# A change to a kernel

A Trainium2 kernel in Tile. Each change is traced through the code before it is run; then its result is given, and at the end why.

## The inputs

From the reference program:

~~~python
D_MODEL = 1024
BATCH = 1
SEQ = 1024
DEPTH = 2
N_MIXERS = 2
EXPAND = 2
D_INNER = EXPAND * D_MODEL
POOL_WINDOWS = (2, 4, 8, 16)
N_POOL_GROUPS = len(POOL_WINDOWS)
POOL_GROUP_DIM = D_INNER // N_POOL_GROUPS
SB_HEADS = 16
SB_QK_DIM = 64
SB_V_DIM = D_INNER // SB_HEADS
SB_QK_WIDTH = SB_HEADS * SB_QK_DIM
Q_BLOCK = 128
RMS_EPS = 1e-6
N_POOL_LAYERS = (DEPTH + 1) // 2
N_SB_LAYERS = DEPTH // 2
kernel_name = "hybrid_pool_stickbreaking_trunk"
_drawn_inputs = setup_inputs
def setup_inputs(seed: int = 0) -> dict:
    key = jax.random.key(seed)
    ks = jax.random.split(key, 10)
    f32 = jnp.float32
    x = jax.random.normal(ks[0], (BATCH, SEQ, D_MODEL), f32)
    norm_g = 1.0 + 0.02 * jax.random.normal(ks[1], (DEPTH, D_MODEL), f32)
    pool_w_in = jax.random.normal(ks[2], (N_POOL_LAYERS, D_MODEL, 2 * D_INNER), f32) * D_MODEL ** -0.5
    pool_w = jax.random.normal(ks[3], (N_POOL_LAYERS, N_POOL_GROUPS, POOL_GROUP_DIM, POOL_GROUP_DIM), f32) * POOL_GROUP_DIM ** -0.5
    pool_scale = 1.0 + 0.02 * jax.random.normal(ks[4], (N_POOL_LAYERS, D_INNER), f32)
    pool_w_out = jax.random.normal(ks[5], (N_POOL_LAYERS, D_INNER, D_MODEL), f32) * D_INNER ** -0.5
    sb_w_in = jax.random.normal(ks[6], (N_SB_LAYERS, D_MODEL, 2 * SB_QK_WIDTH + 2 * D_INNER), f32) * D_MODEL ** -0.5
    sb_w_out = jax.random.normal(ks[7], (N_SB_LAYERS, D_INNER, D_MODEL), f32) * D_INNER ** -0.5
    norm_f = 1.0 + 0.02 * jax.random.normal(ks[8], (D_MODEL,), f32)
    return {"x": x, "norm_g": norm_g, "pool_w_in": pool_w_in, "pool_w": pool_w,
            "pool_scale": pool_scale, "pool_w_out": pool_w_out, "sb_w_in": sb_w_in,
            "sb_w_out": sb_w_out, "norm_f": norm_f}
def setup_inputs(seed=0):
    import zlib
    import numpy as np
    out = dict(_drawn_inputs(seed))
    spreads = {}
    factors = {'norm_g': 3.125, 'pool_scale': 5.804, 'norm_f': 2.996}
    for name, (base, spread) in spreads.items():
        noise = np.random.default_rng([zlib.crc32(name.encode()), seed]).standard_normal(out[name].shape)
        drawn = base * np.exp(spread * noise) if base else spread * noise
        out[name] = __import__('jax').numpy.asarray(drawn.astype(out[name].dtype))
    for name, factor in factors.items():
        out[name] = (out[name] * factor).astype(out[name].dtype)
    return out
~~~

## The kernel

This version passes the check below.

~~~python
import math
from contextlib import ExitStack
import concourse.bass as bass
import concourse.tile as tile
from concourse import mybir
from concourse.masks import make_identity
from concourse._compat import with_exitstack
F32 = mybir.dt.float32
F32R = mybir.dt.float32r
AF = mybir.ActivationFunctionType
ALU = mybir.AluOpType
PSUM = bass.MemoryType.PSUM
P = 128
S = 1024
D = 1024
DI = 2048
NT = S // P
NK = D // P
NH = 16
DK = 64
WINDOWS = (2, 4, 8, 16)
EPS = 1e-6
ZSCALE = 1.0 / math.sqrt(DK)
@with_exitstack
def trunk(ctx, tc, x, g, pw, pg, psc, pwo, sqk, sv, sz, swo, nf, out):
    nc = tc.nc
    act = nc.scalar.activation
    const = ctx.enter_context(tc.tile_pool(name="const", bufs=1))
    resid = ctx.enter_context(tc.tile_pool(name="resid", bufs=1))
    wraw = ctx.enter_context(tc.tile_pool(name="wraw", bufs=2))
    wspl = ctx.enter_context(tc.tile_pool(name="wspl", bufs=5))
    small = ctx.enter_context(tc.tile_pool(name="small", bufs=4))
    ps_d = ctx.enter_context(tc.tile_pool(name="ps_d", bufs=3, space=PSUM))
    ps_q = ctx.enter_context(tc.tile_pool(name="ps_q", bufs=2, space=PSUM))
    ps_t = ctx.enter_context(tc.tile_pool(name="ps_t", bufs=2, space=PSUM))
    ps_o = ctx.enter_context(tc.tile_pool(name="ps_o", bufs=1, space=PSUM))
    h = resid.tile([P, NT, D], F32, name="h")
    uh = resid.tile([P, NK, S], F32R, name="uh")
    ul = resid.tile([P, NK, S], F32R, name="ul")
    xv = x.rearrange("(t p) c -> t p c", p=P)
    for t in range(NT):
        nc.sync.dma_start(h[:, t, :], xv[t])
    g_sb = const.tile([P, 2 * NK], F32, name="g_sb")
    nc.scalar.dma_start(g_sb, g)
    sc_sb = const.tile([P, DI // P], F32, name="sc_sb")
    nc.scalar.dma_start(sc_sb, psc)
    ident = const.tile([P, P], F32, name="ident")
    make_identity(nc, ident)
    mhalf = const.tile([P, 1], F32, name="mhalf")
    nc.gpsimd.memset(mhalf, -0.5)
    ratio = {}
    for w in WINDOWS:
        r = const.tile([P, w - 1], F32, name=f"ratio{w}")
        for j in range(w - 1):
            nc.gpsimd.memset(r[:, j:j + 1], w / (w - 1 - j))
        ratio[w] = r
    def mm3(ps, lh, ll, rh, rl, start, stop):
        nc.tensor.matmul(ps, lhsT=lh, rhs=rh, start=start, stop=False)
        nc.tensor.matmul(ps, lhsT=lh, rhs=rl, start=False, stop=False)
        nc.tensor.matmul(ps, lhsT=ll, rhs=rh, start=False, stop=stop)
    def load_w(*srcs):
        tiles = []
        for src in srcs:
            n = src.shape[-1]
            raw = wraw.tile([P, D], F32, name="w_raw")
            nc.sync.dma_start(raw[:, :n], src)
            for c in range(0, n, 512):
                wh = wspl.tile([P, 512], F32R, name="w_hi")
                wl = wspl.tile([P, 512], F32R, name="w_lo")
                act(wh, raw[:, c:c + 512], AF.Copy)
                nc.vector.tensor_tensor(wl, raw[:, c:c + 512], wh, ALU.subtract)
                tiles.append((wh, wl))
        return tiles
    def rstd_of(t):
        ssq = small.tile([P, 2], F32, name="ssq")
        for n in range(2):
            junk = ps_q.tile([P, 512], F32, name="pq")
            act(junk, h[:, t, n * 512:n * 512 + 512], AF.Square, accum_out=ssq[:, n:n + 1])
        sm = small.tile([P, 1], F32, name="sm")
        nc.vector.tensor_tensor(sm, ssq[:, 0:1], ssq[:, 1:2], ALU.add)
        ms = small.tile([P, 1], F32, name="ms")
        nc.vector.tensor_scalar(ms, sm, 1.0 / D, EPS, ALU.mult, ALU.add)
        rs = small.tile([P, 1], F32, name="rs")
        nc.gpsimd.tensor_tensor(rs, ms, mhalf, ALU.pow)
        return rs
    def normed(t, xt):
        rs = rstd_of(t)
        nc.vector.tensor_scalar_mul(xt, h[:, t, :], rs)
    def transposed(layer, half, xn):
        for k in range(NK):
            tp = ps_t.tile([P, 512], F32, name="pt")
            for j in range(4):
                nc.tensor.transpose(tp[:, j * P:(j + 1) * P], xn[j][:, k * P:(k + 1) * P], ident)
            gc = g_sb[:, layer * NK + k:layer * NK + k + 1]
            cs = slice(half * 512, half * 512 + 512)
            act(uh[:, k, cs], tp, AF.Copy, scale=gc)
            nc.vector.scalar_tensor_tensor(
                ul[:, k, cs], in0=tp, scalar=gc, in1=uh[:, k, cs], op0=ALU.mult, op1=ALU.subtract)
    def proj_ch(w2, half):
        ps = ps_d.tile([P, 512], F32, name="pd")
        cs = slice(half * 512, half * 512 + 512)
        for k in range(NK):
            wh, wl = w2[k // 4]
            ks = slice(k % 4 * P, k % 4 * P + P)
            mm3(ps, wh[:, ks], wl[:, ks], uh[:, k, cs], ul[:, k, cs], k == 0, k == NK - 1)
        return ps
    def gate(w2, half, t):
        ps = proj_ch(w2, half)
        act(t, ps, AF.Sigmoid)
        nc.vector.tensor_tensor(t, ps, t, ALU.mult)
    def out_proj(ys, w4, t):
        for n in range(2):
            po = ps_d.tile([P, 512], F32, name="pd")
            for i, (yh, yl) in enumerate(ys):
                wh, wl = w4[2 * i + n]
                mm3(po, yh, yl, wh, wl, i == 0, i == 1)
            cs = slice(n * 512, n * 512 + 512)
            nc.vector.tensor_tensor(h[:, t, cs], po, h[:, t, cs], ALU.add)
    with tc.tile_pool(name="l0", bufs=2) as l0:
        def xn_tile(t):
            return l0.tile([P, S + 16], F32, name="xb" if t % 2 else "wsum")[:, :D]
        def xb_block(gi, c, w2, pooled):
            w = WINDOWS[gi]
            xb = l0.tile([P, S + 16], F32, name="xb")
            nc.gpsimd.memset(xb[:, S:], 0.0)
            for half in range(2):
                ps = proj_ch(w2, half)
                act(xb[:, half * 512:half * 512 + 512], ps, AF.Copy)
            cur, d = xb, 1
            while d < w:
                nxt = l0.tile([P, S + 16], F32, name="wsum")
                n = S + 16 - 2 * d + 1 if 2 * d < w else S
                n = min(n, S + 16 - d)
                nc.vector.tensor_tensor(nxt[:, :n], cur[:, :n], cur[:, d:d + n], ALU.add)
                cur, d = nxt, 2 * d
            nc.vector.tensor_tensor(cur[:, S - w + 1:S], cur[:, S - w + 1:S], ratio[w], ALU.mult)
            nc.vector.scalar_tensor_tensor(
                cur[:, :S], in0=cur[:, :S], scalar=1.0 / w, in1=xb[:, :S], op0=ALU.mult, op1=ALU.subtract)
            act(pooled[0][:, c, :], cur[:, :S], AF.Copy)
            nc.vector.tensor_tensor(pooled[1][:, c, :], cur[:, :S], pooled[0][:, c, :], ALU.subtract)
        def mixed(gi, o, pooled, t0):
            kb = gi * 4 + o
            (gh, gl), = load_w(pg[kb])
            yh = l0.tile([P, S], F32R, name="y_h", bufs=4)
            yl = l0.tile([P, S], F32R, name="y_l", bufs=4)
            for half in range(2):
                cs = slice(half * 512, half * 512 + 512)
                ps = ps_d.tile([P, 512], F32, name="pd")
                for i in range(4):
                    ks = slice(i * P, (i + 1) * P)
                    mm3(ps, gh[:, ks], gl[:, ks], pooled[0][:, i, cs], pooled[1][:, i, cs], i == 0, i == 3)
                nc.vector.scalar_tensor_tensor(
                    t0[:, cs], in0=ps, scalar=sc_sb[:, kb:kb + 1], in1=t0[:, cs], op0=ALU.mult, op1=ALU.mult)
                act(yh[:, cs], t0[:, cs], AF.Copy)
                nc.vector.tensor_tensor(yl[:, cs], t0[:, cs], yh[:, cs], ALU.subtract)
            return yh, yl
        def y_of(ys, t):
            ts_ = slice(t * P, (t + 1) * P)
            return [(yh[:, ts_], yl[:, ts_]) for yh, yl in ys]
        for half in range(2):
            xn = []
            for t in range(4 * half, 4 * half + 4):
                xn.append(xn_tile(t))
                normed(t, xn[-1])
            transposed(0, half, xn)
        late = None
        for gi in range(len(WINDOWS)):
            pooled = [l0.tile([P, 4, S], F32R, name=f"pooled_{i}", bufs=1) for i in range(2)]
            for c in range(4):
                xb_block(gi, c, load_w(pw[gi * 4 + c]), pooled)
                if late and c == 0:
                    late()
            ys = []
            for o in range(4):
                w2 = load_w(pw[16 + gi * 4 + o])
                t0 = l0.tile([P, S], F32, name="t0")
                for half in range(2):
                    gate(w2, half, t0[:, half * 512:half * 512 + 512])
                if o == 2:
                    late()
                ys.append(mixed(gi, o, pooled, t0))
                if o % 2:
                    def late(ys=ys[-2:], kb=gi * 4 + o - 1, ts_=range(NT)):
                        w4 = load_w(pwo[kb], pwo[kb + 1])
                        for t in ts_:
                            out_proj(y_of(ys, t), w4, t)
        w4 = load_w(pwo[14], pwo[15])
        for half in (1, 0):
            xn = []
            for t in range(4 * half, 4 * half + 4):
                out_proj(y_of(ys[-2:], t), w4, t)
                xn.append(xn_tile(t))
                normed(t, xn[-1])
            transposed(1, half, xn)
    with tc.tile_pool(name="l1", bufs=1) as l1:
        NPAIR = NH // 2
        qk, vt, gt, yt = {}, {}, {}, {}
        def qk_item(head):
            w2 = load_w(sqk[head])
            yield
            for half in (1, 0):
                ps = ps_d.tile([P, 512], F32, name="pd")
                cs = slice(half * 512, half * 512 + 512)
                for k in range(NK):
                    wh, wl = w2[k // 4]
                    ks = slice(k % 4 * P, k % 4 * P + P)
                    mm3(ps, wh[:, ks], wl[:, ks], uh[:, k, cs], ul[:, k, cs], k == 0, k == NK - 1)
                    if k % 2 and k < NK - 1:
                        yield
                q2 = l1.tile([P, 512], F32R, name="q2", bufs=4)
                kh = l1.tile([P, 512], F32R, name="kh", bufs=4)
                kl = l1.tile([P, 512], F32R, name="kl", bufs=4)
                act(kh[64:], ps[64:], AF.Copy)
                nc.vector.tensor_tensor(kl[64:], ps[64:], kh[64:], ALU.subtract)
                act(q2[:64], ps[:64], AF.Copy)
                nc.vector.tensor_tensor(q2[64:], ps[:64], q2[:64], ALU.subtract)
                nc.sync.dma_start(kh[:64].bitcast(F32), kh[64:].bitcast(F32))
                nc.sync.dma_start(kl[:64].bitcast(F32), kl[64:].bitcast(F32))
                qk[head, half] = (q2, kh, kl)
                yield
        def z_item(head):
            w2 = load_w(sz[head])
            yield
            for half in (1, 0):
                ps = ps_d.tile([P, 512], F32, name="pd")
                cs = slice(half * 512, half * 512 + 512)
                for k in range(NK):
                    wh, wl = w2[k // 4]
                    ks = slice(k % 4 * P, k % 4 * P + P)
                    mm3(ps, wh[:, ks], wl[:, ks], uh[:, k, cs], ul[:, k, cs], k == 0, k == NK - 1)
                    if k % 2 and k < NK - 1:
                        yield
                t1 = l1.tile([P, 512], F32, name="t1", bufs=4)
                act(t1, ps, AF.Sigmoid)
                nc.vector.tensor_tensor(t1, ps, t1, ALU.mult)
                gt[head, half] = t1
                yield
        v_w = {}
        def v_item(pr, pieces):
            if pr not in v_w:
                v_w[pr] = load_w(sv[2 * pr], sv[2 * pr + 1])
                yield
            for m in pieces:
                ps = ps_d.tile([P, 512], F32, name="pd")
                for tt in range(2):
                    ts_ = slice((2 * m + tt) * P, (2 * m + tt + 1) * P)
                    pv = ps[:, tt * 256:(tt + 1) * 256]
                    for k in range(NK):
                        wh, wl = v_w[pr][k // 2]
                        ks = slice(k % 2 * 256, k % 2 * 256 + 256)
                        mm3(pv, uh[:, k, ts_], ul[:, k, ts_], wh[:, ks], wl[:, ks], k == 0, k == NK - 1)
                        if k == 3 or (k == 7 and tt == 0):
                            yield
                vh = l1.tile([P, 2, 256], F32R, name="v_h", bufs=6)
                vl = l1.tile([P, 2, 256], F32R, name="v_l", bufs=6)
                pv = ps.rearrange("p (t c) -> p t c", t=2)
                act(vh, pv, AF.Copy)
                nc.vector.tensor_tensor(vl, pv, vh, ALU.subtract)
                vt[pr, m] = (vh, vl)
                yield
        o_w = {}
        def out_item(pr, pieces, last=False):
            if pr not in o_w:
                o_w[pr] = load_w(swo[2 * pr], swo[2 * pr + 1])
                yield
            for m in pieces:
                for tt in range(2):
                    ts_ = slice(tt * P, (tt + 1) * P)
                    ys = [(yt[2 * pr + a, m][0][:, ts_], yt[2 * pr + a, m][1][:, ts_]) for a in range(2)]
                    out_proj(ys, o_w[pr], 2 * m + tt)
                    if last:
                        finish(2 * m + tt)
                    yield
        nfb = []
        ov = out.rearrange("(t p) c -> t p c", p=P)
        def finish(t):
            if not nfb:
                b = wraw.tile([P, D], F32, name="w_raw")
                nc.sync.dma_start(b, nf.broadcast_to([P, D]))
                nfb.append(b)
            rs = rstd_of(t)
            nc.vector.scalar_tensor_tensor(
                h[:, t, :], in0=h[:, t, :], scalar=rs, in1=nfb[0], op0=ALU.mult, op1=ALU.mult)
            nc.sync.dma_start(ov[t], h[:, t, :])
        def groups(p):
            return [range(2 * p, 4), range(4, 8)] if p < 2 else [range(2 * p, 8)]
        class Slot:
            def __init__(self, head, p, gi, ks):
                self.head, self.p, self.gi, self.ks = head, p, gi, ks
                self.first, self.last = gi == 0, gi == len(groups(p)) - 1
                self.a = [None, None]
        carry = {}
        acc = {}
        def scores(s, r):
            i = 2 * s.p + r
            q2 = qk[s.head, i // 4][0]
            _, kh, kl = qk[s.head, s.ks[0] // 4]
            b0 = max(i, s.ks[0])
            n = (s.ks[-1] + 1 - b0) * P
            m = max(n, 256)
            k1 = (s.ks[-1] % 4 + 1) * P
            ql = q2[:, i % 4 * P:i % 4 * P + P]
            ps = ps_q.tile([P, 512], F32, name="pq")
            nc.tensor.matmul(ps[:, :m], lhsT=ql, rhs=kh[:, k1 - m:k1], start=True, stop=False)
            nc.tensor.matmul(ps[:, :m], lhsT=ql, rhs=kl[:, k1 - m:k1], start=False, stop=True)
            pz = ps[:, m - n:m]
            om = l1.tile([P, 513], F32, name="om", bufs=4)
            nc.gpsimd.memset(om[:, 0:1], 1.0)
            act(om[:, 1:1 + n], pz, AF.Sigmoid, scale=-ZSCALE)
            act(pz, pz, AF.Sigmoid, scale=ZSCALE)
            if s.first:
                nc.gpsimd.affine_select(
                    out=om[:, 1:1 + P], in_=om[:, 1:1 + P], pattern=[[1, P]], base=0,
                    channel_multiplier=-1, compare_op=ALU.is_gt, fill=1.0)
            nc.vector.tensor_tensor_scan(
                out=om[:, :1 + n], data0=om[:, :1 + n], data1=om[:, :1 + n],
                initial=1.0 if s.first else carry[r], op0=ALU.mult, op1=ALU.bypass)
            carry[r] = om[:, n:n + 1]
            nc.vector.tensor_tensor(om[:, :n], pz, om[:, :n], ALU.mult)
            if s.first:
                nc.gpsimd.affine_select(
                    out=om[:, :P], in_=om[:, :P], pattern=[[1, P]], base=0,
                    channel_multiplier=-1, compare_op=ALU.is_gt, fill=0.0)
            s.a[r] = (om, b0)
        def turned(s, jp):
            j0 = s.ks[2 * jp]
            tp = ps_t.tile([P, 512], F32, name="pt")
            cut = j0 < s.a[1][1]
            for c, (r, j) in enumerate(((0, j0), (0, j0 + 1), (1, j0 + 1), (1, j0))):
                om, b0 = s.a[r]
                if j >= b0:
                    nc.tensor.transpose(tp[:, c * P:(c + 1) * P], om[:, (j - b0) * P:(j - b0 + 1) * P], ident)
            ah = l1.tile([P, 512], F32R, name="at_h", bufs=3)
            al = l1.tile([P, 512], F32R, name="at_l", bufs=3)
            n = 512
            if cut:
                n = 384
                nc.gpsimd.memset(ah[:, n:].bitcast(F32), 0.0)
                nc.gpsimd.memset(al[:, n:].bitcast(F32), 0.0)
            act(ah[:, :n], tp[:, :n], AF.Copy)
            nc.vector.tensor_tensor(al[:, :n], tp[:, :n], ah[:, :n], ALU.subtract)
            return ah, al
        def weighed(s, jp, ah, al):
            pr, a = divmod(s.head, 2)
            if s.first and jp == 0:
                acc["po"] = ps_o.tile([P, 256], F32, name="po")
            po = acc["po"]
            end = s.last and 2 * jp + 2 == len(s.ks)
            vh, vl = vt[pr, s.ks[2 * jp] // 2]
            vs = slice(a * P, (a + 1) * P)
            def cols(t, j):
                if j:
                    return t[:, P:3 * P]
                return t.rearrange("p (c q) -> p c q", q=P)[:, 0:4:3, :]
            for j in range(2):
                mm3(po, vh[:, j, vs], vl[:, j, vs], cols(ah, j), cols(al, j),
                    s.first and jp == 0 and j == 0, end and j == 1)
            if end:
                t1 = gt[s.head, s.p // 2][:, s.p % 2 * 256:s.p % 2 * 256 + 256]
                nc.vector.tensor_tensor(t1, po, t1, ALU.mult)
                yh = l1.tile([P, 256], F32R, name="y_h", bufs=9)
                yl = l1.tile([P, 256], F32R, name="y_l", bufs=9)
                act(yh, t1, AF.Copy)
                nc.vector.tensor_tensor(yl, t1, yh, ALU.subtract)
                yt[s.head, s.p] = (yh, yl)
        order = []
        for pr in range(NPAIR):
            nxt = pr + 1
            a_list = [(("v", pr, 0), v_item(pr, (1, 0)))]
            if pr:
                a_list += [(("o", pr - 1), out_item(pr - 1, (3, 2, 1, 0)))]
            a_list += [(("q", 2 * pr + 1), qk_item(2 * pr + 1)), (("z", 2 * pr + 1), z_item(2 * pr + 1))]
            b_list = []
            if nxt < NPAIR:
                b_list = [(("q", 2 * nxt), qk_item(2 * nxt)), (("z", 2 * nxt), z_item(2 * nxt)),
                          (("v", nxt, 1), v_item(nxt, (3, 2)))]
            order += [a_list, b_list]
        head0 = [(("q", 0), qk_item(0)), (("z", 0), z_item(0)), (("v", 0, 1), v_item(0, (3, 2)))]
        QUANTA = {"q": 9, "z": 9, "v": 9, "o": 9}
        queue = []
        done = set()
        def dense():
            while queue:
                key, gen = queue[0]
                try:
                    next(gen)
                    return True
                except StopIteration:
                    done.add(key)
                    queue.pop(0)
            return False
        def need(key):
            while key not in done:
                assert queue
                dense()
        queue += head0
        while dense():
            pass
        slots = []
        for head in range(NH):
            ps_ = (3, 2, 1, 0)
            for p in ps_:
                for gi, ks in enumerate(groups(p)):
                    slots.append(Slot(head, p, gi, ks))
        def needs(s):
            pr = s.head // 2
            need(("q", s.head))
            need(("z", s.head))
            need(("v", pr, 1))
            if s.p < 2:
                need(("v", pr, 0))
        per_head = len(slots) // NH
        scores(slots[0], 0)
        scores(slots[0], 1)
        rate = 0
        for n, s in enumerate(slots):
            if n % per_head == 0:
                left = sum(QUANTA[key[0]] for key, _ in queue)
                queue += order[s.head]
                total = left + sum(QUANTA[key[0]] for key, _ in order[s.head])
                rate = total / (per_head * 6)
                due = 0.0
            steps = []
            if n + 1 < len(slots):
                steps += [lambda r=r: scores(slots[n + 1], r) for r in range(2)]
            got = {}
            njp = len(s.ks) // 2
            for jp in range(njp):
                steps.append(lambda jp=jp: got.__setitem__(jp, turned(s, jp)))
            for jp in range(njp):
                steps.append(lambda jp=jp: weighed(s, jp, *got[jp]))
            needs(s)
            for i, step in enumerate(steps):
                if i < 2 and n + 1 < len(slots):
                    need(("q", slots[n + 1].head))
                step()
                due += rate * 6 / len(steps)
                while due >= 1:
                    dense()
                    due -= 1
        while dense():
            pass
        queue += [(("o", NPAIR - 1), out_item(NPAIR - 1, (3, 2, 1, 0), True))]
        while dense():
            pass
def _blocks(w, rows, cols):
    import numpy as np
    K, N = w.shape
    w = w.reshape(K // rows, rows // P, P, N // cols, cols)
    return np.ascontiguousarray(w.transpose(3, 0, 2, 1, 4)).reshape(-1, P, rows // P * cols)
def kernel(x, norm_g, pool_w_in, pool_w, pool_scale, pool_w_out, sb_w_in, sb_w_out, norm_f):
    import numpy as np
    import concourse.bacc as bacc
    from concourse.bass_utils import run_bass_kernel_spmd
    a = {}
    a["x"] = np.ascontiguousarray(x[0, ::-1, :])
    a["g"] = np.ascontiguousarray(norm_g.reshape(2 * NK, P).T)
    a["pw"] = _blocks(pool_w_in[0], D, P)
    a["pg"] = np.concatenate([_blocks(pool_w[0, i], 512, P) for i in range(4)])
    a["psc"] = np.ascontiguousarray(pool_scale[0].reshape(DI // P, P).T)
    a["pwo"] = np.ascontiguousarray(pool_w_out[0].reshape(DI // P, P, D))
    q, k, v, z = np.split(sb_w_in[0], [1024, 2048, 4096], axis=1)
    qk = np.concatenate([q.reshape(D, NH, DK), k.reshape(D, NH, DK)], axis=2).reshape(D, 2048)
    a["sqk"] = _blocks(qk, D, P)
    a["sv"] = _blocks(v, 512, 256)
    a["sz"] = _blocks(z, D, P)
    a["swo"] = np.ascontiguousarray(sb_w_out[0].reshape(DI // P, P, D))
    a["nf"] = np.ascontiguousarray(norm_f.reshape(1, D))
    nc = bacc.Bacc("TRN2", target_bir_lowering=False, num_devices=1, dynamic_dma_scratch_size=1024)
    arrays, args = {}, []
    for name, v_ in a.items():
        arrays[f"in_{name}"] = v_
        args.append(nc.dram_tensor(f"in_{name}", v_.shape, mybir.dt.from_np(v_.dtype), kind="ExternalInput").ap())
    args.append(nc.dram_tensor("out_0", (S, D), F32, kind="ExternalOutput").ap())
    with tile.TileContext(nc) as tc:
        trunk(tc, *args)
    r = run_bass_kernel_spmd(nc, [arrays], core_ids=[0])
    return np.ascontiguousarray(r.results[0]["out_0"][::-1]).reshape(1, S, D)
~~~

## The check

Each version is built for the chip and then run in the instruction-level simulator with its race detector on. The run must end, and the outputs must be finite and agree with the reference within bounds. A version can fail by a data race, a semaphore race, a deadlock, NaN or inf, wrong values, a read of memory that it has not written, or a refusal by the build. The simulator fills memory that was never written with NaN and refuses most reads of bytes that still belong to an earlier tile. Tile gives a tile its slot at its first write; tiles of one tag take their slots in the order in which the code first writes them, while other ready work may be reordered; a deadlock over slots is found when the kernel is built. The race detector takes semaphore waits and drains, with what follows from them, as order. Queue order serves between TensorE's matmuls and transposes, except in the row-tile case below; on another engine it does not order a compute instruction's write after an earlier compute instruction's read, whatever the distance. It also counts as data races, when nothing orders them, two engines on one PSUM bank and 32-partition quadrant, reads included; two matmuls from different row tiles of one tiling mode into one bank and quadrant; and two Pool instructions in which different Q7 cores both read or both write the same 16 partitions, the cores being counted from each operand's start partition. A wait on an engine's compute instruction covers its earlier compute instructions. Most reads of SBUF or PSUM bytes last written under another tensor's name are refused, padding included.

## Change 1, to the kernel above

~~~diff
--- before.py
+++ after.py
@@ -22,7 +22,7 @@
 EPS = 1e-6
 ZSCALE = 1.0 / math.sqrt(DK)
 @with_exitstack
-def trunk(ctx, tc, x, g, pw, pg, psc, pwo, sqk, sv, sz, swo, nf, out):
+def trunk(ctx, tc, x, xt, g, pw, pg, psc, pwo, sqk, sv, sz, swo, nf, out):
     nc = tc.nc
     act = nc.scalar.activation
     const = ctx.enter_context(tc.tile_pool(name="const", bufs=1))
@@ -37,15 +37,14 @@
     h = resid.tile([P, NT, D], F32, name="h")
     uh = resid.tile([P, NK, S], F32R, name="uh")
     ul = resid.tile([P, NK, S], F32R, name="ul")
-    xv = x.rearrange("(t p) c -> t p c", p=P)
-    for t in range(NT):
-        nc.sync.dma_start(h[:, t, :], xv[t])
     g_sb = const.tile([P, 2 * NK], F32, name="g_sb")
     nc.scalar.dma_start(g_sb, g)
     sc_sb = const.tile([P, DI // P], F32, name="sc_sb")
     nc.scalar.dma_start(sc_sb, psc)
     ident = const.tile([P, P], F32, name="ident")
     make_identity(nc, ident)
+    ones = const.tile([P, P], F32, name="ones")
+    nc.gpsimd.memset(ones, 1.0)
     mhalf = const.tile([P, 1], F32, name="mhalf")
     nc.gpsimd.memset(mhalf, -0.5)
     ratio = {}
@@ -96,18 +95,14 @@
             act(uh[:, k, cs], tp, AF.Copy, scale=gc)
             nc.vector.scalar_tensor_tensor(
                 ul[:, k, cs], in0=tp, scalar=gc, in1=uh[:, k, cs], op0=ALU.mult, op1=ALU.subtract)
-    def proj_ch(w2, half):
-        ps = ps_d.tile([P, 512], F32, name="pd")
+    def proj_ch(w2, half, pool=None):
+        ps = pool.tile([P, 512], F32, name="pq") if pool else ps_d.tile([P, 512], F32, name="pd")
         cs = slice(half * 512, half * 512 + 512)
         for k in range(NK):
             wh, wl = w2[k // 4]
             ks = slice(k % 4 * P, k % 4 * P + P)
             mm3(ps, wh[:, ks], wl[:, ks], uh[:, k, cs], ul[:, k, cs], k == 0, k == NK - 1)
         return ps
-    def gate(w2, half, t):
-        ps = proj_ch(w2, half)
-        act(t, ps, AF.Sigmoid)
-        nc.vector.tensor_tensor(t, ps, t, ALU.mult)
     def out_proj(ys, w4, t):
         for n in range(2):
             po = ps_d.tile([P, 512], F32, name="pd")
@@ -119,13 +114,48 @@
     with tc.tile_pool(name="l0", bufs=2) as l0:
         def xn_tile(t):
             return l0.tile([P, S + 16], F32, name="xb" if t % 2 else "wsum")[:, :D]
+        rsb = l0.tile([P, S], F32, name="rsb", bufs=1)
+        xv = x.rearrange("(t p) c -> t p c", p=P)
+        def load_ut(half):
+            cs = slice(half * 512, half * 512 + 512)
+            for k in range(0, NK, 2):
+                xs = xn_tile(k // 2)
+                for j in range(2):
+                    kk = k + j
+                    xj = xs[:, j * 512:(j + 1) * 512]
+                    nc.sync.dma_start(xj, xt[kk * P:(kk + 1) * P, cs])
+                    act(uh[:, kk, cs], xj, AF.Copy, scale=g_sb[:, kk:kk + 1])
+                    nc.vector.scalar_tensor_tensor(
+                        ul[:, kk, cs], in0=xj, scalar=g_sb[:, kk:kk + 1], in1=uh[:, kk, cs],
+                        op0=ALU.mult, op1=ALU.subtract)
+        def load_h(half):
+            for t in range(4 * half, 4 * half + 4):
+                nc.sync.dma_start(h[:, t, :], xv[t])
+        def factors(half):
+            ps = ps_t.tile([P, 512], F32, name="pt")
+            for j in range(4):
+                rs = rstd_of(4 * half + j)
+                dg = l0.tile([P, P], F32, name="dg")
+                nc.vector.tensor_scalar_mul(dg, ident, rs)
+                nc.tensor.matmul(ps[:, j * P:(j + 1) * P], lhsT=ones, rhs=dg, start=True, stop=True)
+            act(rsb[:, half * 512:half * 512 + 512], ps, AF.Copy)
+        def scaled(dst, ps, half):
+            nc.vector.tensor_tensor(dst, ps, rsb[:, half * 512:half * 512 + 512], ALU.mult)
+        def gate(w2, half, t):
+            ps = proj_ch(w2, half)
+            scaled(t, ps, half)
+            act(ps, t, AF.Sigmoid)
+            nc.vector.tensor_tensor(t, ps, t, ALU.mult)
         def xb_block(gi, c, w2, pooled):
             w = WINDOWS[gi]
             xb = l0.tile([P, S + 16], F32, name="xb")
             nc.gpsimd.memset(xb[:, S:], 0.0)
+            if gi == 0 and c == 0:
+                pss = first
+            else:
+                pss = [proj_ch(w2, half) for half in range(2)]
             for half in range(2):
-                ps = proj_ch(w2, half)
-                act(xb[:, half * 512:half * 512 + 512], ps, AF.Copy)
+                scaled(xb[:, half * 512:half * 512 + 512], pss[half], half)
             cur, d = xb, 1
             while d < w:
                 nxt = l0.tile([P, S + 16], F32, name="wsum")
@@ -157,17 +187,22 @@
         def y_of(ys, t):
             ts_ = slice(t * P, (t + 1) * P)
             return [(yh[:, ts_], yl[:, ts_]) for yh, yl in ys]
-        for half in range(2):
-            xn = []
-            for t in range(4 * half, 4 * half + 4):
-                xn.append(xn_tile(t))
-                normed(t, xn[-1])
-            transposed(0, half, xn)
+        w_first = load_w(pw[0])
+        load_ut(0)
+        first = [proj_ch(w_first, 0, ps_q)]
+        load_ut(1)
+        first.append(proj_ch(w_first, 1, ps_q))
+        w_second = load_w(pw[1])
+        load_h(0)
+        load_h(1)
+        factors(0)
+        factors(1)
         late = None
         for gi in range(len(WINDOWS)):
             pooled = [l0.tile([P, 4, S], F32R, name=f"pooled_{i}", bufs=1) for i in range(2)]
             for c in range(4):
-                xb_block(gi, c, load_w(pw[gi * 4 + c]), pooled)
+                w2 = (w_first, w_second)[c] if gi == 0 and c < 2 else load_w(pw[gi * 4 + c])
+                xb_block(gi, c, w2, pooled)
                 if late and c == 0:
                     late()
             ys = []
@@ -322,6 +357,14 @@
                     out=om[:, :P], in_=om[:, :P], pattern=[[1, P]], base=0,
                     channel_multiplier=-1, compare_op=ALU.is_gt, fill=0.0)
             s.a[r] = (om, b0)
+        ready = []
+        def at_tiles():
+            return (l1.tile([P, 512], F32R, name="at_h", bufs=3), l1.tile([P, 512], F32R, name="at_l", bufs=3))
+        def zeroed():
+            t = at_tiles()
+            for x_ in t:
+                nc.gpsimd.memset(x_[:, 384:].bitcast(F32), 0.0)
+            ready.append(t)
         def turned(s, jp):
             j0 = s.ks[2 * jp]
             tp = ps_t.tile([P, 512], F32, name="pt")
@@ -330,13 +373,8 @@
                 om, b0 = s.a[r]
                 if j >= b0:
                     nc.tensor.transpose(tp[:, c * P:(c + 1) * P], om[:, (j - b0) * P:(j - b0 + 1) * P], ident)
-            ah = l1.tile([P, 512], F32R, name="at_h", bufs=3)
-            al = l1.tile([P, 512], F32R, name="at_l", bufs=3)
-            n = 512
-            if cut:
-                n = 384
-                nc.gpsimd.memset(ah[:, n:].bitcast(F32), 0.0)
-                nc.gpsimd.memset(al[:, n:].bitcast(F32), 0.0)
+            ah, al = ready.pop() if ready else at_tiles()
+            n = 384 if cut else 512
             act(ah[:, :n], tp[:, :n], AF.Copy)
             nc.vector.tensor_tensor(al[:, :n], tp[:, :n], ah[:, :n], ALU.subtract)
             return ah, al
@@ -410,6 +448,7 @@
             if s.p < 2:
                 need(("v", pr, 0))
         per_head = len(slots) // NH
+        pending = []
         scores(slots[0], 0)
         scores(slots[0], 1)
         rate = 0
@@ -423,13 +462,12 @@
             steps = []
             if n + 1 < len(slots):
                 steps += [lambda r=r: scores(slots[n + 1], r) for r in range(2)]
-            got = {}
-            njp = len(s.ks) // 2
-            for jp in range(njp):
-                steps.append(lambda jp=jp: got.__setitem__(jp, turned(s, jp)))
-            for jp in range(njp):
-                steps.append(lambda jp=jp: weighed(s, jp, *got[jp]))
+            for jp in range(len(s.ks) // 2):
+                steps.append(lambda jp=jp: pending.append((s, jp, *turned(s, jp))))
+                steps.append(lambda: len(pending) > 1 and weighed(*pending.pop(0)))
             needs(s)
+            if s.first:
+                zeroed()
             for i, step in enumerate(steps):
                 if i < 2 and n + 1 < len(slots):
                     need(("q", slots[n + 1].head))
@@ -438,6 +476,7 @@
                 while due >= 1:
                     dense()
                     due -= 1
+        weighed(*pending.pop())
         while dense():
             pass
         queue += [(("o", NPAIR - 1), out_item(NPAIR - 1, (3, 2, 1, 0), True))]
@@ -454,6 +493,7 @@
     from concourse.bass_utils import run_bass_kernel_spmd
     a = {}
     a["x"] = np.ascontiguousarray(x[0, ::-1, :])
+    a["xt"] = np.ascontiguousarray(x[0, ::-1, :].T)
     a["g"] = np.ascontiguousarray(norm_g.reshape(2 * NK, P).T)
     a["pw"] = _blocks(pool_w_in[0], D, P)
     a["pg"] = np.concatenate([_blocks(pool_w[0, i], 512, P) for i in range(4)])
~~~

### Trace

1. The hunks in order.
 - `trunk` gains the argument `xt`.
 - The early loads of `h` move out, and `ones` (512 B per partition) joins `const`.
 - `proj_ch` may take its PSUM tile from a passed pool under name `pq`.
 - `gate` is rewritten inside `l0` and now multiplies by `rsb`.
 - New in `l0` are `rsb` (4096 B, bufs=1), `dg` (512 B, two slots), `load_ut`, `load_h`, `factors` and `scaled`.
 - `xb_block` uses the list `first` for gi 0, c 0.
 - The layer 0 prologue is replaced by `w_first`, `load_ut`, two projections in `ps_q`, `w_second`, loads of `h` and the factors.
 - In `l1`, `zeroed` and `ready` make `at_h`/`at_l` early, and `pending` delays `weighed` by one step.
 - The host adds `a["xt"]`.

2. Are the arguments in line? The dict `a` inserts `xt` right after `x`, and the signature reads `x, xt, g`. `xt` has shape [1024, 1024], channels by reversed positions. `xt[kk * P:(kk + 1) * P, cs]` is [128, 512], which matches `xj`. These agree.

3. Is the arithmetic sound? Previously `uh` held transpose(h * rs) * g. Now `uh`/`ul` hold xt * g, and the projection is multiplied by the position's rs. Positions are output columns, so rs must vary along the free dimension. `matmul(..., lhsT=ones, rhs=dg)` gives out[m, n] = sum over k of ones[k, m] * dg[k, n] = rs[n] on every row m, since `dg` is `ident` scaled by partition. `rsb[:, half * 512 + j * 128 + n]` is then the factor of tile 4*half+j. In `gate`, t = ps * rsb, ps becomes sigmoid(t), then t = ps * t, which is silu with one PSUM input per instruction. The values are right wherever this runs.

4. Does it fit in SBUF? Both pools are summed in bytes.
 - const: 64 + 64 + 512 + 512 + 32 + 32 + 32 + 32 + 64 = 1344. resid: 98304. wraw: 8192. wspl: 20480. small: 16 slots of 32 B = 512. Together these are 128832.
 - l0: xb 8320, wsum 8320, pooled 32768, y_h 16384, y_l 16384, t0 8192, rsb 4096, dg 1024 = 95488. The total is 224320.
 - l1: q2/kh/kl 24576, t1 8192, v 24576, om 4 * 2080 = 8320, at 12288, y 18432 = 96384. The total is 225216.
 - The Trainium skill's SBUF page gives 229376 active bytes. The kernel asks for a scratch of 1024, which leaves 228352. Both totals fit, and the l0 total is even below the old l1 total of 224704, which was built.

5. PSUM: the pools hold 3 + 2 + 2 + 1 = 8 banks. This requires that `pq` be one tag by its `name`, for `junk` in `rstd_of`, `ps` in `scores` and now `ps` in `proj_ch`. Were tags taken from variable names, `ps_q` alone would already have needed four banks in the earlier version, for a total above eight. So all `pq` tiles share two slots.

6. The prologue run by hand, following tag `pq`:
 - `first = [proj_ch(w_first, 0, ps_q)]`: pq tile 1, first written by a matmul, takes slot A.
 - `first.append(proj_ch(w_first, 1, ps_q))`: pq tile 2 takes slot B.
 - `load_h(0)`, `load_h(1)`: no PSUM.
 - `factors(0)`: j = 0 calls `rstd_of(0)`, which runs `junk = ps_q.tile([P, 512], F32, name="pq")` and writes it with `act(junk, h[...], AF.Square, accum_out=ssq...)`. This is pq tile 3, and it needs slot A or B.

7. When is slot A or B released? A slot is free after the last accessor of its tile. For `first[0]` that accessor is in `xb_block(0, 0, ...)`: `scaled(xb[:, 0:512], pss[0], 0)`, which is `tensor_tensor(dst, ps, rsb[:, 0:512], ALU.mult)`. For `first[1]` it is the same line with `rsb[:, 512:1024]`.

8. Can these reads run before tile 3 gets a slot? `rsb[:, 0:512]` is written only by `act(rsb[...], ps, AF.Copy)` at the end of `factors(0)`. That reads the four `ones` x `dg` matmuls, `dg` needs `rs`, `rs` needs `ms`, `sm` and `ssq`, and `ssq` is written only by the `act` into `junk`. The chain is: junk needs slot A or B, the slot needs `scaled`, `scaled` needs `rsb`, and `rsb` needs `junk`. The cycle is closed. The second half offers no way out, since `rsb[:, 512:]` needs `rstd_of(4)`, whose junk tiles are pq tiles 11 and 12.

9. Could reordering rescue it? Tiles of one tag are first written in code order, so `first[0]` and `first[1]` take both slots before any junk tile. Nothing else reads or frees them, and `ps_d` and `ps_t` are separate pools with their own slots. No schedule avoids the cycle.

10. Remaining places, briefly. In `wspl` there are 5 slots per tag: `w_first` and `w_second` use 4. The first extra pair of pw[2] takes the fifth, and its other half waits for `w_first`'s matmuls, which do not depend on rsb. In `load_ut`, tiles of `xb` and `wsum` alternate with two slots each and are freed by their own `act` and subtract, so no cycle arises there.

11. The `l1` part: `zeroed()` runs at each `s.first`, and the next `turned` is jp 0 of that slot. It pops `ready`, and `cut` holds only there (ks[0] = 2p against b0 = 2p+1). For a second group ks[0] = 4 exceeds i, so `cut` is false. At most one older pair is pending beside the zeroed one, and a third slot exists. `pending` keeps order, so `po` opens and closes its groups in sequence, with the last popped after the loop. The zeroed columns 384: are written before the reads by `cols(ah, 0)`. This side closes.

12. Weighing: operands are legal, space fits and the arithmetic holds. The fault is the slot cycle on `ps_q`, certain on every schedule and met while the kernel is scheduled at build. The forecast is a deadlock over slots.

Verdict before the run: it deadlocks (chance of passing: 3 in 100).

### Result

The version deadlocked.

~~~text
DeadlockException: Deadlock detected!
Tile xb_464 (needed by I-465, InstMemset from kernel.py::152) is waiting for a slot of tag 'xb' (without tag= or offset=, a tile's tag is its name) of pool 'l0' (bufs=2); all of that tag's slots are held by xb_384, xb_394.
Tile pq_268 (needed by I-269, InstActivation from kernel.py::77) is waiting for a slot of tag 'pq' (without tag= or offset=, a tile's tag is its name) of pool 'ps_q' (bufs=2); all of that tag's slots are held by pq_170, pq_223.
Tile pd_491 (needed by I-492, InstMatmult from kernel.py::57) is waiting for a slot of tag 'pd' (without tag= or offset=, a tile's tag is its name) of pool 'ps_d' (bufs=3); all of that tag's slots are held by pd_396, pd_421, pd_466.
Tile w_raw_701 (needed by I-702, InstDMACopy from kernel.py::65) is waiting for a slot of tag 'w_raw' (without tag= or offset=, a tile's tag is its name) of pool 'wraw' (bufs=2); all of that tag's slots are held by w_raw_594, w_raw_661.
Tile w_hi_600 (needed by I-602, InstActivation from kernel.py::69) is waiting for a slot of tag 'w_hi' (without tag= or offset=, a tile's tag is its name) of pool 'wspl' (bufs=5); all of that tag's slots are held by w_hi_456, w_hi_460, w_hi_526, w_hi_530, w_hi_596.
If the tiles on a line above must be live at the same time, raise bufs= for their tag or give some of them another tag.
  line 515, in kernel: with tile.TileContext(nc) as tc:
~~~

## Trying a fix

Steps 6 to 8 found this fault. The message's pq_268, needed by activation I-269, is the first `junk`; pq_170 and pq_223 are `first[0]` and `first[1]`. The xb, pd, w_raw and w_hi lines are work stalled behind it. The projections need slots outside `ps_q`.

~~~diff
--- before.py
+++ after.py
@@ -190,7 +190,7 @@
         w_first = load_w(pw[0])
         load_ut(0)
-        first = [proj_ch(w_first, 0, ps_q)]
+        first = [proj_ch(w_first, 0)]
         load_ut(1)
-        first.append(proj_ch(w_first, 1, ps_q))
+        first.append(proj_ch(w_first, 1))
         w_second = load_w(pw[1])
         load_h(0)
~~~

The two early projections take two of the three `pd` slots. Until `scaled` frees them, nothing on its path wants a `pd` tile: `junk` uses `ps_q` and the factor matmuls use `ps_t`. The next block's first projection has the third slot and its second waits for a release that can now come. Eight banks and both SBUF totals stay as counted. The remaining risk is a fault in the delayed `weighed` or early `zeroed` tiles, which this deadlock hid; their slot counts appear sufficient. Chance of passing: 88 in 100.

The patched version passed the check.

The run confirms that the build and the check now pass; the patched version was not run on a chip. The patch cures the fault: the same projections still run before the statistics. It gives up slack in `ps_d`: while they wait, one slot of three is left, so the next block's second projection waits for a `scaled`. The `pool` parameter of `proj_ch` is left without a caller and could go.

## Why change 1 failed

The deciding rule is the check's stated one: a tile takes its slot at its first write, and tiles of one tag are first written in code order, so no reordering lets `junk` in ahead of `first`. In the kernel before the change the same `junk` line was safe, because `proj_ch` wrote only `ps_d` and no `pq` tile held its slot while it waited on the statistics that `junk` serves.

On a chip. The build stops while the instructions are being ordered, so no program exists and nothing reaches a chip.

The trace in hindsight. The forecast of a deadlock over slots was right, and steps 6 to 9 decided it.

A recount agrees with the trace: 1344 bytes in `const`, 224320 for layer 0, 225216 for layer 1, and eight junk tiles in `factors(0)`, so `rstd_of(4)` has tiles 11 and 12. The message settles the point in step 5 that the tag is the name.

The failing run left the arithmetic of step 3 and the `pending` order of step 11 unsettled. The patched version keeps those lines and passed, and no second fault showed.

To carry over. When a change keeps tiles alive, in PSUM or in SBUF, until a later factor arrives, list every tile of the same pool and tag that computing this factor must first write. If the waiting tiles hold all `bufs` slots and the factor needs one more, the build deadlocks.
